# A change to a kernel

A Trainium2 kernel in Tile. Each change is traced through the code before it is run; then its result is given, and at the end why.

## The inputs

From the reference program:

~~~python
D_MODEL = 2048
BATCH = 1
SEQ = 1024
DEPTH = 1
D_MIX = D_MODEL
D_GMLP = D_MIX // 2
D_LRU = D_MIX - D_GMLP
CHUNK = 128
GMLP_HEAD_DIM = 128
N_GMLP_HEADS = D_GMLP // GMLP_HEAD_DIM
LRU_BLOCK = 128
N_LRU_BLOCKS = D_LRU // LRU_BLOCK
CONV_WIDTH = 4
LRU_C = 8.0
D_PLE = 256
EPS = 1e-6
D_IN_PROJ = 3 * D_GMLP + 2 * D_LRU
kernel_name = "hymba_gmlp_rglru_sandwich_ple"
_first_inputs = setup_inputs
_narrow_inputs = setup_inputs
~~~

The reference program's inputs, by name, type and shape:

~~~text
x: float32 [1, 1024, 2048]
p: float32 [1, 1, 1024, 256]
pre_g: float32 [1, 2048]
w_in: float32 [1, 2048, 5120]
gmlp_ln_g: float32 [1, 1024]
gmlp_ln_b: float32 [1, 1024]
gmlp_ws: float32 [1, 8, 128, 128]
gmlp_bs: float32 [1, 8, 128]
conv_w: float32 [1, 4, 1, 1024]
conv_b: float32 [1, 1024]
w_a: float32 [1, 8, 128, 128]
b_a: float32 [1, 8, 128]
w_x: float32 [1, 8, 128, 128]
b_x: float32 [1, 8, 128]
lam: float32 [1, 1024]
gmlp_out_g: float32 [1, 1024]
lru_out_g: float32 [1, 1024]
w_out: float32 [1, 2048, 2048]
post_g: float32 [1, 2048]
w_pe: float32 [1, 256, 2048]
w_pg: float32 [1, 2048, 2048]
~~~

## The kernel

This version passes the check below. Parts that the changes do not touch are left out, as marked.

~~~python
from contextlib import ExitStack
import concourse.bass as bass
import concourse.tile as tile
from concourse import mybir
from concourse.masks import make_identity
from concourse._compat import with_exitstack
F32 = mybir.dt.float32
F32R = mybir.dt.float32r
AF = mybir.ActivationFunctionType
ALU = mybir.AluOpType
P = 128
T = 1024
D = 2048
TH = 512
NH = 8
NC = 4
EPS = 1e-6
N_RAW = 5
N_HL = 3
N_ACT = 32
N_LD = 4
N_H = 8
_COLS = [("pre_g", 16), ("ln_g", 8), ("ln_b", 8), ("conv_w", 32), ("conv_b", 8), ("b_a", 8),
         ("b_x", 8), ("lam", 8), ("gmlp_out_g", 8), ("lru_out_g", 8), ("post_g", 16)]
_OFF = {}
_n = 0
for _name, _w in _COLS:
    _OFF[_name] = _n
    _n += _w
# ... lines 30 to 38 stand in the diff
def block_kernel(ctx: ExitStack, tc: tile.TileContext, xq, pT, w_v, w_l1, w_l2, w_u1, w_u2, w_o1, w_o2, w_g1,
                 w_g2, w_e, wsT, w_ax, cols, bs, outq):
    nc = tc.nc
    cpool = ctx.enter_context(tc.tile_pool(name="const", bufs=1))
    pool = ctx.enter_context(tc.tile_pool(name="work", bufs=1))
    zp = ctx.enter_context(tc.tile_pool(name="zp", bufs=8, space=bass.MemoryType.PSUM))
    dpool = ctx.enter_context(tc.tile_pool(name="spill", bufs=1, space=bass.MemoryType.DRAM))
    HALF = [slice(0, TH), slice(TH, T)]
    load, store = nc.sync, nc.scalar
    def dram(name, *shape):
        return dpool.tile(list(shape), F32, name=name)
    def quarters(name):
# ... lines 51 to 57 stand in the diff
    ones_r = cpool.tile([P, P], F32R, name="ones_r")
    ones = ones_r.bitcast(F32)
    ident = cpool.tile([P, P], F32, name="ident")
    def col(name, i):
        o = _OFF[name] + i
        return cv[:, o:o + 1]
    def t_raw():
        return pool.tile([P, T], F32, tag="raw", bufs=N_RAW, name="w_raw")
    def t_act(name, dtype=F32, shape=(P, 2, TH)):
        return pool.tile(list(shape), dtype, tag="act", bufs=N_ACT, name=name)
    def t_ld(name, shape=(P, 2, TH), dtype=F32):
        return pool.tile(list(shape), dtype, tag="ld", bufs=N_LD, name=name)
    def t_h(name):
        return pool.tile([P, TH], F32, tag="h", bufs=N_H, name=name)
    def psum(name="z"):
        return zp.tile([P, TH], F32, tag="z", name=name)
    def sub(out, a, b, engine=None):
        (engine or nc.vector).tensor_tensor(out=out, in0=a, in1=b, op=ALU.subtract)
    def add(out, a, b, engine=None):
        (engine or nc.vector).tensor_tensor(out=out, in0=a, in1=b, op=ALU.add)
    def mul(out, a, b, engine=None):
        (engine or nc.vector).tensor_tensor(out=out, in0=a, in1=b, op=ALU.mult)
    def copy(out, src):
        nc.scalar.activation(out=out, in_=src, func=AF.Copy)
    def split(hi, lo, src):
        copy(hi, src)
        sub(lo, src, hi.bitcast(F32))
# ... lines 85 to 94 left out
        ps = psum("g")
# ... lines 96 to 103 left out
    def spread(src, dst):
# ... lines 105 to 108 left out
        for r in (hi, lo):
            dgs.append(pool.tile([P, 4, P], F32R, tag="h", bufs=N_H, name="diag"))
# ... lines 111 to 113 left out
        ps = psum("g")
# ... lines 115 to 118 left out
    def add_sq(acc, src, first, tmp=None):
        if first:
            nc.scalar.activation(out=acc, in_=src, func=AF.Square)
        else:
            tmp = t_h("sq") if tmp is None else tmp
            nc.scalar.activation(out=tmp, in_=src, func=AF.Square)
            add(acc, acc, tmp, nc.gpsimd)
    smalls = {}
    def norm(accs, n, s, j, wait):
        yield wait
        small = cpool.tile([P, 4], F32, tag="small", bufs=4, name="small")
        smalls[j] = small
        rms_small(accs, n, small)
        yield 1
# ... lines 133 to 139 stand in the diff
            tc.add_manual_dep(ins.ins, marks[-1].ins.name,
                              mybir.DependencyInfo(mybir.DependencyClass.Sync, mybir.DependencyReason.DATA),
                              reason="load_late")
    def spawn(task):
        wait(task, [0, task])
    def wait(task, entry):
        n = next(task, None)
        if n is not None:
            entry[0] = n
            tasks.append(entry)
    def tick():
        for entry in tasks[:]:
            entry[0] -= 1
            if entry[0] <= 0 and entry in tasks:
                tasks.remove(entry)
                wait(entry[1], entry)
    def has(d, j):
        while j not in d:
            assert tasks, j
            print("forced", j, len(marks))
            tick()
        return d[j]
# ... lines 162 to 168 stand in the diff
        while n < len(steps):
            for m in range(0 if n == 0 else n + W_AHEAD, n + W_AHEAD + 1):
                if m < len(steps):
                    steps[m].hl = steps[m].prep()
            tick()
            for m in range(n, min(n + A_AHEAD + 1, len(steps))):
                if m - n <= steps[m].lead:
# ... lines 176 to 182 stand in the diff
            if steps[n].post is not None:
                steps[n].post()
            n += 1
        while tasks:
            tick()
    def weights(src, start=False):
        raw = t_raw()
        if start:
            for c in HALF:
                load.dma_start(out=raw[:, c], in_=src[:, c])
        else:
            load.dma_start(out=raw, in_=src)
        return raw
    def heads(raw, start=False):
        hl = pool.tile([P, 2, T], F32R, tag="hl", bufs=N_HL, name="w_hl")
        for c in HALF if start else (slice(0, T),):
# ... lines 199 to 208 stand in the diff
            self.made[v, c] = a
        def again(self, d, c):
            t = t_ld("t")
            load_late(t, d[c])
            return t
# ... lines 214 to 239 stand in the diff
                self.put("T4", c, x21)
        def calls(self, v, cs):
            return [lambda v=v, c=c: self.make(v, c) for c in cs]
# ... lines 243 to 249 stand in the diff
            m = 8 // self.n
            def mm(hl):
                pss = get()
                for i in range(m):
                    kp = j * m + i
                    a = [x[:, kp % 2] for x in self.acts.made[v, kp // 2]]
                    for n, (w, x) in enumerate(((0, 0), (1, 0), (0, 1))):
                        for u, ps in enumerate(pss):
                            o = (i * self.n + u) * P
                            ins = nc.tensor.matmul(ps, lhsT=hl[:, w, o:o + P], rhs=a[x],
# ... lines 260 to 263 left out
            return Step(prep, mm, (lambda: [f() for f in post]) if post else None,
                        self.acts.calls(v, range(j * m // 2, (j * m + m + 1) // 2)))
        def bank(self):
            pss = []
            def get():
                if not pss:
                    pss.extend(psum() for _ in range(self.n))
                return pss
# ... lines 272 to 355 stand in the diff
        def p2(self, u, ps):
            self.t[u] = t_h("c11")
            copy(self.t[u], ps)
        def p1(self, u, ps):
            t = self.t[u]
            add(t, t, ps)
            self.done(self.at + u, t)
        def put(self, k, u, ps):
            t = t_h(k)
            copy(t, ps)
            store.dma_start(out=self.d[self.at + u][k], in_=t)
        def u2(self, u, ps):
            self.put("u2", u, ps)
        def u4(self, u, ps):
            self.put("u4", u, ps)
    class Last2:
        def __init__(self, d, at, n, done):
# ... lines 373 to 381 stand in the diff
            self.done(self.at + u, 3, t)
        def p74(self, u, ps):
            t = self.t[u, "u2"]
            add(t, t, ps)
            self.done(self.at + u, 2, t)
        def p3(self, u, ps):
# ... lines 388 to 394 stand in the diff
    store.dma_start(out=cv, in_=cols)
    make_identity(nc, ident)
    nc.vector.tensor_scalar(out=ones_r, in0=ident, scalar1=0.0, scalar2=1.0, op0=ALU.mult, op1=ALU.add)
    cs = cpool.tile([P, 8], F32, name="cs")
    ncs = cpool.tile([P, 8], F32, name="ncs")
    def softplus8():
# ... lines 401 to 447 left out
    def v_pass(j, n):
        pss = []
        def mm(i, c, hl, a):
            if not pss:
                pss.extend(psum() for _ in range(4))
            for e in range(2):
                for m, (x, w) in enumerate(((0, 0), (0, 1), (1, 0))):
                    for b, ps in enumerate(pss):
                        ins = nc.tensor.matmul(ps, lhsT=a[x][:, e, b * P:(b + 1) * P],
                                               rhs=hl[:, w, e * TH:(e + 1) * TH],
                                               start=(i, c, e, m) == (0, 0, 0, 0),
                                               stop=(i, c, e, m) == (1, NC - 1, 1, 2))
                        if (e, m, b) == (0, 0, 0):
                            marks.append(ins)
        def out(b):
            has(rb, j)
            t = t_h("v")
            nc.scalar.activation(out=t, in_=pss[b], func=AF.Gelu_apprx_tanh, scale=smalls[j][:, b:b + 1])
            nc.vector.bn_stats(out=st[:, 4 * j + b, n], in_=t)
            store.dma_start(out=v_d[4 * j + b][:, n], in_=t)
# ... lines 468 to 471 left out
        for i, c in order:
            first = (j, n, i, c) == (0, 0, 0, 0)
            a = []
            def acts(i=i, c=c, a=a):
# ... lines 476 to 481 left out
                elif j == 0:
                    load_x(2 * i + 1, c)
            def post(i=i, c=c):
                if (i, c) == order[-1]:
                    if n == 0:
                        spawn(norm([accx[j][:, 0], accx[j][:, 1]], D, rb, j, 1))
                    spawn(finish())
# ... lines 489 to 496 stand in the diff
        x = xr.pop((q, c))
        for e in range(2):
            nc.vector.scalar_tensor_tensor(out=t[:, e], in0=x[:, e],
                                           scalar=col("pre_g", 8 * (q // 2) + 2 * c + e),
# ... lines 501 to 517 stand in the diff
        ws = t_ld("ws", (P, NH, P))
        load_late(ws, wsT)
        for h in range(NH):
            nc.gpsimd.affine_select(out=ws[:, h], in_=ws[:, h], compare_op=ALU.is_ge, fill=0.0,
                                    base=0, pattern=[[1, P]], channel_multiplier=-1)
        mb = t_ld("mb", (P, NH, P))
        load_late(mb, bs.broadcast_to([P, NH * P]).rearrange("p (h t) -> p h t", h=NH))
# ... lines 525 to 546 left out
        for j in range(2):
            for h in range(NH):
# ... lines 549 to 553 left out
                m = t_h("m")
                nc.vector.scalar_tensor_tensor(
                    out=m.rearrange("p (c t) -> p c t", c=4), in0=ps.rearrange("p (c t) -> p c t", c=4),
                    scalar=col("ln_g", h), in1=mb[:, h].unsqueeze(1).broadcast_to([P, 4, P]),
                    op0=ALU.mult, op1=ALU.add)
# ... lines 559 to 567 stand in the diff
    class Lru:
        def __init__(self, b):
            self.b = b
        def load(self):
            b = self.b
            if b == 0:
                new_acc("b")
            self.xb, self.g = t_act("xb"), t_act("gb")
            load_late(self.xb[:, 0], l_d[b]["c11"])
            load_late(self.xb[:, 1], l_d[b]["u4"])
            load_late(self.g[:, 0], l_d[b]["u2"])
            wg = cpool.tile([P, 2 * P], F32, tag="wg", bufs=1, name="wg")
            load_late(wg, w_ax[b])
            self.wgs = cpool.tile([P, 2, 2 * P], F32R, tag="wgs", bufs=1, name="wgs")
            split(self.wgs[:, 0], self.wgs[:, 1], wg)
        def p7(self, u, ps):
            add(self.g[:, 1], self.xb[:, 1], ps)
        def p74(self, u, ps):
            add(self.g[:, 0], self.g[:, 0], ps)
        def p3(self, u, ps):
            add(self.xb[:, 1], self.xb[:, 1], ps)
            spawn(self.rest())
        def rest(self):
            b, g = self.b, self.g.rearrange("p a b -> p (a b)")
            xb = self.xb.rearrange("p a b -> p (a b)")
            xc = t_act("xc", shape=(P, T))
            cw = [col("conv_w", 4 * b + j) for j in range(4)]
            nc.vector.tensor_scalar(out=xc, in0=xb, scalar1=cw[3], scalar2=col("conv_b", b),
                                    op0=ALU.mult, op1=ALU.add)
            for j in (2, 1, 0):
                n = 3 - j
                nc.vector.scalar_tensor_tensor(out=xc[:, n:], in0=xb[:, :T - n], scalar=cw[j],
# ... lines 600 to 606 stand in the diff
                pss = [psum("g") for _ in HALF]
                for m, (w, x) in enumerate(((wh, xch), (wh, xcl), (wl, xch))):
                    for ps, s in zip(pss, HALF):
                        nc.tensor.matmul(ps, lhsT=w, rhs=x[:, s], start=m == 0, stop=m == 2)
                for ps, s in zip(pss, HALF):
                    nc.scalar.activation(out=dst[:, s], in_=ps, func=AF.Sigmoid, bias=col(bias, b))
            th, q = t_act("th", shape=(P, T)), t_act("q", shape=(P, T))
# ... lines 614 to 628 left out
            if b == NH - 1:
                for j, c in enumerate(HALF):
                    spawn(norm([acc["b"][:, c]], D // 2, s_b, j, 2))
    s_b, s_a, s_o = {}, {}, {}
    def put_u(h, k):
        def f(u, ps):
            t = t_h(k)
            copy(t, ps)
            store.dma_start(out=u_d[h][k], in_=t)
        return f
# ... lines 639 to 663 stand in the diff
            mul(g, g, u)
            mul(m, m, g)
# ... lines 666 to 700 stand in the diff
        normed.add((q, c))
        load_late(t, y_d[q][c])
        i, j = q // 2, q % 2
        s = has(s_b if i else s_a, j)
        for e in range(2):
            nc.vector.scalar_tensor_tensor(out=t[:, e], in0=t[:, e],
                                           scalar=col("lru_out_g" if i else "gmlp_out_g", 2 * c + e),
                                           in1=s, op0=ALU.mult, op1=ALU.mult)
# ... lines 709 to 740 stand in the diff
            t = t_ld("p")
# ... lines 742 to 816 stand in the diff
    import concourse.bacc as bacc
    from concourse.bass_utils import run_bass_kernel_spmd
    f = {k: np.asarray(v) for k, v in inputs.items()}
    def units(n1, n2, k1, k2, sizes):
        tiles = []
        at = 0
        for n in sizes:
# ... lines 824 to 836 left out
    u, v, ga, xb, gb = (w_in[:, 1024 * i:1024 * (i + 1)] for i in range(5))
# ... lines 838 to 841 left out
    o_n = (w_out[:, :1024], w_out[:, 1024:], 0, 1024)
    g_n = (w_pg[:, :1024], w_pg[:, 1024:], 0, 1024)
    cols = {
# ... lines 845 to 849 left out
        "b_a": f["b_a"][0].T,
        "b_x": f["b_x"][0].T,
        "lam": f["lam"][0].reshape(8, P).T,
        "gmlp_out_g": f["gmlp_out_g"][0].reshape(8, P).T,
        "lru_out_g": f["lru_out_g"][0].reshape(8, P).T,
        "post_g": f["post_g"][0].reshape(16, P).T,
    }
    arrays = {
# ... lines 858 to 872 stand in the diff
        "bs": f["gmlp_bs"][0].reshape(1, NH * P),
    }
    arrays = {k: np.ascontiguousarray(v) for k, v in arrays.items()}
    nc = bacc.Bacc("TRN2", target_bir_lowering=False, num_devices=1, dynamic_dma_scratch_size=1024)
    args = [nc.dram_tensor(k, v.shape, mybir.dt.from_np(v.dtype), kind="ExternalInput").ap()
            for k, v in arrays.items()]
    args.append(nc.dram_tensor("outq", (4, NH, P, TH), F32, kind="ExternalOutput").ap())
# ... lines 880 to 884 left out
~~~

## The check

Each version is built for the chip and then run in the instruction-level simulator with its race detector on. The run must end, and the outputs must be finite and agree with the reference within bounds. A version can fail by a data race, a semaphore race, a deadlock, NaN or inf, wrong values, a read of memory that it has not written, or a refusal by the build. The simulator fills memory that was never written with NaN and refuses most reads of bytes that still belong to an earlier tile. Tile gives a tile its slot at its first write; tiles of one tag take their slots in the order in which the code first writes them, while other ready work may be reordered; a deadlock over slots is found when the kernel is built.

## Change 1, to the kernel above

~~~diff
--- before.py
+++ after.py
@@ -30,9 +30,11 @@
 NCOL = _n
 TWOS = (2, 2, 2, 2)
 ONES = (1,) * 8
-SET2 = (2, 1, 1, 1, 1, 2)
-SET2_END = (2, 1, 1, 1, 1, 1, 1)
 PAIRS = ((2, 2), (2, 2))
+SETS = ((2, 2), (1,), (1,), (2,))
+SET1 = (2, 2, 1, 1, 2)
+B1 = (2, 2, 2, 1, 1)
+B2 = (2, 1, 1, 2, 2)
 W_AHEAD = 2
 A_AHEAD = 3
 @with_exitstack
@@ -51,7 +53,6 @@
         return [[dram(f"{name}{q}_{c}", P, 2, TH) for c in range(NC)] for q in range(4)]
     xn_d, y_d, yn_d, o_d, h_d = (quarters(n) for n in ("xn", "y", "yn", "o", "h"))
     m_d = [[dram(f"m{h}_{j}", P, TH) for j in range(2)] for h in range(NH)]
-    pe_d = [dram(f"pe{u}", P, 4, TH) for u in range(NH)]
     def parts(name, n, names):
         return [{k: dram(f"{name}{u}_{k}", P, TH) for k in names} for u in range(n)]
     cv = cpool.tile([P, NCOL], F32, name="cv")
@@ -133,7 +134,7 @@
         dst = pool.tile([P, TH], F32, tag="s", bufs=4, name="s")
         yield from spread(small, dst)
         s[j] = dst
-    marks, steps, tasks = [], [], []
+    marks, steps, tasks, early = [], [], [], {}
     def load_late(out, src):
         ins = load.dma_start(out=out, in_=src)
         if marks:
@@ -162,7 +163,7 @@
     class Step:
         def __init__(self, prep, mm, post=None, acts=()):
             self.prep, self.mm, self.post, self.acts = prep, mm, post, list(acts)
-            self.hl, self.now, self.lead = None, [], A_AHEAD
+            self.hl, self.lead = None, A_AHEAD
             steps.append(self)
     def issue():
         n = 0
@@ -176,7 +177,7 @@
                     for f in steps[m].acts:
                         f()
                     steps[m].acts = ()
-            for f in steps[n].now:
+            for f in early.get(n, ()):
                 f()
             steps[n].mm(steps[n].hl)
             steps[n].hl = None
@@ -199,10 +200,10 @@
             split(hl[:, 0, c], hl[:, 1, c], raw[:, c])
         return hl
     class Acts:
-        def __init__(self, name, fetch, t2_d=None, t1_d=None, made_t=False):
-            self.fetch, self.made, self.made_t = fetch, {}, made_t
-            self.t2_d = t2_d or [dram(f"{name}t2_{c}", P, 2, TH) for c in range(NC)]
-            self.t1_d = t1_d
+        def __init__(self, name, fetch, t_d=None, made_t=False, wide=None, apart=False):
+            self.fetch, self.made, self.made_t, self.apart = fetch, {}, made_t, apart
+            self.wide, self.keep_t1 = wide or t_ld, True
+            self.t1_d, self.t2_d = t_d or [[dram(f"{name}t{n}_{c}", P, 2, TH) for c in range(NC)] for n in (1, 2)]
         def put(self, v, c, src):
             a = t_act("a" + v + "h", F32R), t_act("a" + v + "l", F32R)
             split(a[0], a[1], src)
@@ -214,26 +215,27 @@
         def make(self, v, c):
             if (v, c) in self.made:
                 return
-            if v in ("11", "21"):
-                self.put(v, c, self.fetch({"11": 0, "21": 2}[v], c))
+            if v in ("11", "12", "21") or v == "22" and self.apart:
+                self.put(v, c, self.fetch({"11": 0, "12": 1, "21": 2, "22": 3}[v], c))
+            elif v in ("T1", "T2") and self.made_t:
+                self.put(v, c, self.again(self.t2_d if v == "T2" else self.t1_d, c))
             elif v in ("T1", "T2"):
-                if self.made_t:
-                    self.put(v, c, self.again(self.t2_d if v == "T2" else self.t1_d, c))
-                    return
-                x11, x12 = self.fetch(0, c), self.fetch(1, c)
+                x11, x12 = self.fetch(0, c), self.fetch(1, c, self.wide)
                 sub(x11, x12, x11)
-                x22 = self.fetch(3, c)
-                sub(x22, x22, x11)
-                store.dma_start(out=self.t2_d[c], in_=x22)
-                self.put("T2", c, x22)
-                if self.t1_d is not None:
+                x22 = self.fetch(3, c, self.wide)
+                t2 = t_ld("t2")
+                sub(t2, x22, x11)
+                store.dma_start(out=self.t2_d[c], in_=t2)
+                self.put("T2", c, t2)
+                if self.keep_t1:
                     store.dma_start(out=self.t1_d[c], in_=x11)
                 self.put("T1", c, x11)
             elif v in ("T3", "22"):
                 x12, x22 = self.fetch(1, c), self.fetch(3, c)
                 sub(x12, x22, x12)
                 self.put("T3", c, x12)
-                self.put("22", c, x22)
+                if not self.apart:
+                    self.put("22", c, x22)
             else:
                 x21, t2 = self.fetch(2, c), self.again(self.t2_d, c)
                 sub(x21, x21, t2)
@@ -243,7 +245,7 @@
     class Group:
         def __init__(self, w, n, acts):
             self.w, self.n, self.acts = w, n, acts
-            self.raws = {}
+            self.raws, self.keep, self.s_d = {}, False, None
         def raw(self, q, j):
             return weights(self.w[j, q])
         def step(self, get, v, j, prep, fresh=True, post=None):
@@ -272,84 +274,134 @@
             return get
         def each(self, f, get, last):
             return [lambda u=u: f(u, get()[u]) for u in range(self.n)] if last else []
-        def set1a(self, p1, p2):
+        def set1a(self, p2):
             tiles, end = range(self.n), self.n - 1
             pb = self.bank()
-            self.pa = self.bank()
             for j in tiles:
                 self.step(pb, "21", j, lambda j=j: heads(self.raw(1, j)), True, self.each(p2, pb, j == end))
+        def set1b(self, p1):
+            tiles, end = range(self.n), self.n - 1
+            self.pa = self.bank()
+            def prep(j):
+                raw = self.raw(0, j)
+                if self.keep:
+                    self.raws[0, j] = raw
+                return heads(raw)
             for j in tiles:
-                self.step(self.pa, "11", j, lambda j=j: heads(self.raw(0, j)), True,
+                self.step(self.pa, "11", j, lambda j=j: prep(j), True,
                           self.each(p1, self.pa, j == end))
-        def set1b(self, u2, u4):
-            tiles, end, s1 = range(self.n), self.n - 1, {}
-            def prep_t2(j):
-                a21, a22, a11 = self.raw(2, j), self.raw(3, j), self.raw(0, j)
+        def set1c(self, u2):
+            tiles, end = range(self.n), self.n - 1
+            def prep(j):
+                a11 = self.raws.pop((0, j)) if self.keep else self.raw(0, j)
+                a21, a22 = self.raw(2, j), self.raw(3, j)
                 add(a21, a21, a22)
                 sub(a22, a21, a11)
-                s1[j] = a21
+                if self.s_d is None:
+                    self.raws["s1", j] = a21
+                else:
+                    store.dma_start(out=self.s_d[j], in_=a21)
                 return heads(a22)
             for j in tiles:
-                self.step(self.pa, "T2", j, lambda j=j: prep_t2(j), False, self.each(u2, self.pa, j == end))
+                self.step(self.pa, "T2", j, lambda j=j: prep(j), False, self.each(u2, self.pa, j == end))
+        def set1d(self, u4):
+            tiles, end = range(self.n), self.n - 1
+            def prep(j):
+                return heads(self.raws.pop(("s1", j)) if self.s_d is None else weights(self.s_d[j]))
             for j in tiles:
-                self.step(self.pa, "T1", j, lambda j=j: heads(s1.pop(j)), False,
-                          self.each(u4, self.pa, j == end))
-        def set2(self, p7, p74, p3, late=False):
-            tiles, r = range(self.n), self.raws
-            end = self.n - 1
-            pa, pb = self.bank(), self.bank()
+                self.step(self.pa, "T1", j, lambda j=j: prep(j), False, self.each(u4, self.pa, j == end))
+        def plain(self, v1, v2, second, done):
+            tiles, end = range(self.n), self.n - 1
+            banks = self.bank(), self.bank()
             first = len(steps)
-            def prep_t3(j):
+            for m, (v, k) in enumerate(((v1, second), (v2, 1 - second))):
+                for i in range(2):
+                    for j in tiles:
+                        self.step(banks[i], v, j, lambda q=2 * i + k, j=j: heads(self.raw(q, j)), m == 0,
+                                  self.each(lambda u, ps, i=i: done(i, u, ps), banks[i], m and j == end))
+            return steps[first:]
+        def set2(self, p7, p74, p3, late=True):
+            first = len(steps)
+            self.set2_7(p7)
+            if not late:
+                self.set2_4(p74, False)
+            self.set2_3(p3, late)
+            if late:
+                self.set2_4(p74, True)
+            return steps[first:]
+        def set2_7(self, p7):
+            tiles, end = range(self.n), self.n - 1
+            self.pa = self.bank()
+            def prep(j):
                 a11, a21 = self.raw(0, j), self.raw(2, j)
                 sub(a11, a11, a21)
-                r["s3", j] = a11
+                self.raws["s3", j] = a11
                 return heads(a11)
-            def prep_22(j):
-                a12 = self.raw(1, j)
+            for j in tiles:
+                self.step(self.pa, "T3", j, lambda j=j: prep(j), True, self.each(p7, self.pa, j == end))
+        def s4(self, j, a22):
+            a12 = self.raw(1, j)
+            sub(a12, a12, a22, nc.gpsimd)
+            add(a12, a12, self.raws.pop(("s3", j)))
+            return a12
+        def set2_4(self, p74, late):
+            tiles, end = range(self.n), self.n - 1
+            def prep(j):
                 if late:
-                    r["22", j] = self.raw(3, j)
-                a22 = r["22", j] if late else r.pop(("22", j))
-                sub(a12, a12, a22, nc.gpsimd)
-                add(a12, a12, r.pop(("s3", j)))
-                return heads(a12)
-            def prep_t4(j):
+                    return heads(self.raws.pop(("22", j)))
+                a22 = self.raw(3, j)
+                if self.s_d is None:
+                    self.raws["22", j] = a22
+                else:
+                    store.dma_start(out=self.s_d[j], in_=self.s4(j, a22))
+                return heads(a22)
+            for j in tiles:
+                self.step(self.pa, "T4", j, lambda j=j: prep(j), False, self.each(p74, self.pa, j == end))
+        def set2_3(self, p3, late):
+            tiles, end = range(self.n), self.n - 1
+            pb = self.bank()
+            def prep(j):
                 if late:
-                    return heads(r.pop(("22", j)))
-                r["22", j] = self.raw(3, j)
-                return heads(r["22", j])
-            def t4():
-                for j in tiles:
-                    self.step(pa, "T4", j, lambda j=j: prep_t4(j), False, self.each(p74, pa, j == end))
+                    self.raws["22", j] = self.raw(3, j)
+                    return heads(self.s4(j, self.raws["22", j]))
+                if self.s_d is None:
+                    return heads(self.s4(j, self.raws.pop(("22", j))))
+                return heads(weights(self.s_d[j]))
             for j in tiles:
-                self.step(pa, "T3", j, lambda j=j: prep_t3(j), True, self.each(p7, pa, j == end))
-            if not late:
-                t4()
-            for j in tiles:
-                self.step(pb, "22", j, lambda j=j: prep_22(j), True, self.each(p3, pb, j == end))
-            if late:
-                t4()
-            return steps[first:]
+                self.step(pb, "22", j, lambda j=j: prep(j), True, self.each(p3, pb, j == end))
     def groups(w, sizes, acts):
         at = 0
         for n in sizes:
             yield at, Group(w[at:at + n], n, acts)
             at += n
-    def set1(w, sets, acts, make):
-        at = 0
+    sums = [0]
+    def sum_places(n):
+        sums[0] += 1
+        return [dram(f"s{sums[0]}_{j}", P, T) for j in range(n)]
+    def set1(w, at, sets, acts, make, early_half=False):
         for sizes in sets:
-            first, both = len(steps), []
+            both = []
             for n in sizes:
                 both.append((Group(w[at:at + n], n, acts), make(at, n)))
+                both[-1][0].keep = sizes == (1,)
                 at += n
             for g, f in both:
-                g.set1a(f.p1, f.p2)
+                g.set1a(f.p2)
             for g, f in both:
-                g.set1b(f.u2, f.u4)
-        return steps[first:]
-    def ahead(some, calls):
-        n = -(-len(calls) // len(some))
-        for i, s in enumerate(some):
-            s.now.extend(calls[i * n:(i + 1) * n])
+                g.set1b(f.p1)
+            if early_half and sizes is sets[-1]:
+                for g, f in both:
+                    g.s_d = sum_places(g.n)
+                    g.set1c(f.u2)
+                for g, f in both:
+                    g.set1d(f.u4)
+            else:
+                for g, f in both:
+                    g.set1c(f.u2)
+                    g.set1d(f.u4)
+    def ahead(at, calls):
+        for i, f in enumerate(calls):
+            early.setdefault(at[i * len(at) // len(calls)], []).append(f)
     class First1:
         def __init__(self, d, at, done):
             self.d, self.at, self.done, self.t = d, at, done, {}
@@ -373,9 +425,10 @@
             self.d, self.at, self.n, self.done, self.t = d, at, n, done, {}
         def load(self):
             for u in range(self.n):
-                for k in ("u4", "u2"):
-                    self.t[u, k] = t_h(k)
-                    load_late(self.t[u, k], self.d[self.at + u][k])
+                t = t_act("u42")
+                for i, k in enumerate(("u4", "u2")):
+                    self.t[u, k] = t[:, i]
+                    load_late(t[:, i], self.d[self.at + u][k])
         def p7(self, u, ps):
             t = t_h("c22")
             add(t, self.t[u, "u4"], ps)
@@ -388,7 +441,7 @@
             t = self.t[u, "u4"]
             add(t, t, ps)
             self.done(self.at + u, 1, t)
-        def run(self, group, late=False):
+        def run(self, group, late=True):
             some = group.set2(self.p7, self.p74, self.p3, late)
             some[0].acts.append(self.load)
             return some
@@ -489,8 +542,8 @@
             Step(lambda i=i, c=c, first=first: heads(weights(w_v[c, 2 * n + i], first), first),
                  lambda hl, i=i, c=c, a=a: mm(i, c, hl, a), post, [acts])
         return steps[-len(order):]
-    def fetch_x(q, c):
-        t = t_ld("xn")
+    def fetch_x(q, c, new=t_ld):
+        t = new("xn")
         if (q, c) not in xr:
             load_late(t, xn_d[q][c])
             return t
@@ -501,17 +554,18 @@
                                            in1=has(rb, q % 2), op0=ALU.mult, op1=ALU.mult)
         store.dma_start(out=xn_d[q][c], in_=t)
         return t
-    xt1_d = [dram(f"xt1_{c}", P, 2, TH) for c in range(NC)]
-    ax1 = Acts("x", fetch_x, t1_d=xt1_d)
+    ax1 = Acts("x", fetch_x)
     v_pass(0, 0)
     v_pass(0, 1)
     v_pass(1, 0)
-    some = v_pass(1, 1)
-    some[0].acts.append(softplus8)
-    ahead(some, ax1.calls("11", range(NC)) + ax1.calls("21", range(NC)))
+    first = len(steps)
+    v_pass(1, 1)
+    steps[first].acts.append(softplus8)
+    ahead(range(first, first + 8), ax1.calls("21", range(NC)) + ax1.calls("11", range(NC)))
+    first = len(steps)
     l_d = parts("l", NH, ("c11", "u2", "u4"))
     u_d = parts("u", NH, ("p7", "p74", "p3"))
-    some = set1(w_l1, PAIRS, ax1, lambda at, n: First1(
+    set1(w_l1, 0, SETS, ax1, lambda at, n: First1(
         l_d, at, lambda u, t: store.dma_start(out=l_d[u]["c11"], in_=t)))
     def mixing():
         yield 1
@@ -559,9 +613,11 @@
                 store.dma_start(out=m_d[h][j], in_=m)
                 if h % 2:
                     yield 1
-    ax2 = Acts("x", fetch_x, t2_d=ax1.t2_d)
-    some[7].now.append(lambda: spawn(mixing()))
-    ahead(some[8:], [f for c in range(NC) for f in ax2.calls("T3", [c]) + ax2.calls("22", [c])])
+    ax2 = Acts("x", fetch_x, (ax1.t1_d, ax1.t2_d))
+    ahead(range(first, first + 8, 2), ax1.calls("T2", range(NC)))
+    first = len(steps) - 8
+    ahead([first], [lambda: spawn(mixing())])
+    ahead(range(first + 2, first + 8), ax2.calls("T3", range(NC)))
     acc = {}
     def new_acc(name):
         acc[name] = pool.tile([P, T], F32, tag="acc", bufs=1, name=name)
@@ -600,7 +656,7 @@
                                                in1=xc[:, n:], op0=ALU.mult, op1=ALU.add)
             xch, xcl = t_act("xch", F32R, (P, T)), t_act("xcl", F32R, (P, T))
             split(xch, xcl, xc)
-            yield 3
+            yield 4
             r, i = t_act("r", shape=(P, T)), t_act("i", shape=(P, T))
             for n, (dst, bias) in enumerate(((r, "b_a"), (i, "b_x"))):
                 wh, wl = self.wgs[:, 0, n * P:(n + 1) * P], self.wgs[:, 1, n * P:(n + 1) * P]
@@ -639,25 +695,32 @@
     for at in range(NH + 1):
         if at < NH:
             l = Lru(at)
-            some = Group(w_l2[at:at + 1], 1, ax2).set2(l.p7, l.p74, l.p3, late=at == 0)
+            some = Group(w_l2[at:at + 1], 1, ax2).set2(l.p7, l.p74, l.p3)
             some[0].acts.append(l.load)
         if at > 0:
             some = Group(w_u2[at - 1:at], 1, ax2).set2(*(put_u(at - 1, k) for k in ("p7", "p74", "p3")))
-    ax3 = Acts("x", fetch_x, t2_d=ax1.t2_d, t1_d=xt1_d, made_t=True)
-    ahead(some[1:], ax3.calls("11", range(NC)))
+    ax3 = Acts("x", fetch_x, (ax1.t1_d, ax1.t2_d), made_t=True)
+    ahead(range(len(steps) - 2, len(steps)), ax3.calls("21", range(NC)))
     class LastU:
         def __init__(self, at, n):
             self.at, self.n, self.t = at, n, {}
         def load(self, j):
             for n in range(self.n):
                 h = self.at + n
-                for k in ("p3", "p7") if j else ("p74",):
-                    self.t[n, k] = t_h(k)
-                    load_late(self.t[n, k], u_d[h][k])
-                self.t[n, j] = t_h("m")
-                load_late(self.t[n, j], m_d[h][j])
-        def gated(self, n, j, u, g):
-            h, m = self.at + n, self.t.pop((n, j))
+                if j:
+                    t = t_act("p37")
+                    self.t[n, 1, "u"], self.t[n, 1, "g"] = t[:, 0], t[:, 1]
+                    load_late(t[:, 0], u_d[h]["p3"])
+                    load_late(t[:, 1], u_d[h]["p7"])
+                    self.t[n, 1, "m"] = t_h("m")
+                else:
+                    t = t_act("p74m")
+                    self.t[n, 0, "g"], self.t[n, 0, "m"] = t[:, 0], t[:, 1]
+                    load_late(t[:, 0], u_d[h]["p74"])
+                load_late(self.t[n, j, "m"], m_d[h][j])
+        def gated(self, n, j):
+            h = self.at + n
+            m, u, g = (self.t.pop((n, j, k)) for k in ("m", "u", "g"))
             nc.scalar.activation(out=u, in_=u, func=AF.Gelu_apprx_tanh)
             mul(m, m, u)
             nc.scalar.activation(out=u, in_=g, func=AF.Sigmoid)
@@ -666,35 +729,43 @@
             store.dma_start(out=y_d[j][h // 2][:, h % 2], in_=m)
             if (h, j) == (0, 0):
                 new_acc("a")
-            add_sq(acc["a"][:, HALF[j]], m, h == 0, u)
+            if self.at < NH - 4:
+                add_sq(acc["a"][:, HALF[j]], m, h == 0, u)
+                return
+            nc.scalar.activation(out=u, in_=m, func=AF.Square)
+            if h < NH - 2:
+                add(acc["a"][:, HALF[j]], acc["a"][:, HALF[j]], u)
+                return
+            squares_a[j].append(u)
             if h == NH - 1:
-                spawn(norm([acc["a"][:, HALF[j]]], D // 2, s_a, j, 1))
+                spawn(norm([acc["a"][:, HALF[j]], *squares_a[j]], D // 2, s_a, j, 1))
         def p2(self, n, ps):
-            self.t[n] = t_h("u0")
-            copy(self.t[n], ps)
+            self.t[n, 0, "u"] = t_h("u0")
+            copy(self.t[n, 0, "u"], ps)
         def p1(self, n, ps):
-            add(self.t[n], self.t[n], ps)
+            add(self.t[n, 0, "u"], self.t[n, 0, "u"], ps)
         def u2(self, n, ps):
-            g = self.t.pop((n, "p74"))
+            g = self.t[n, 0, "g"]
             add(g, g, ps)
-            self.gated(n, 0, self.t.pop(n), g)
+            self.gated(n, 0)
         def u4(self, n, ps):
-            u1, g1 = self.t.pop((n, "p3")), self.t.pop((n, "p7"))
-            add(g1, g1, ps)
-            add(u1, u1, ps)
-            self.gated(n, 1, u1, g1)
+            u, g = self.t[n, 1, "u"], self.t[n, 1, "g"]
+            add(g, g, ps)
+            add(u, u, ps)
+            self.gated(n, 1)
+    squares_a = {0: [], 1: []}
     lasts = []
     def last_u(at, n):
         lasts.append(LastU(at, n))
         return lasts[-1]
     first = len(steps)
-    some = set1(w_u1, ((2, 2), (2,), (2,)), ax3, last_u)
-    for l, n in zip(lasts, (8, 12, 20, 28)):
-        for j in range(2):
-            steps[first + n + 2 * j].acts.append(lambda l=l, j=j: l.load(j))
+    set1(w_u1, 0, PAIRS, ax3, last_u, True)
+    for l, ns in zip(lasts, ((8, 10), (12, 14), (24, 28), (26, 30))):
+        for j, n in enumerate(ns):
+            steps[first + n].acts.append(lambda l=l, j=j: l.load(j))
     normed = set()
-    def fetch_y(q, c):
-        t = t_ld("y")
+    def fetch_y(q, c, new=t_ld):
+        t = new("y")
         if (q, c) in normed:
             load_late(t, yn_d[q][c])
             return t
@@ -709,32 +780,84 @@
         store.dma_start(out=yn_d[q][c], in_=t)
         return t
     o_u = parts("ou", NH, ("u2", "u4"))
-    started = set()
-    def done_o(u, q, t, last=None):
+    started, squares = set(), {0: [], 1: []}
+    def done_o(u, q, t):
         store.dma_start(out=o_d[q][u // 2][:, u % 2], in_=t)
         j = q % 2
-        if last is not None:
+        if u >= NH - 2 and q > 0:
             sq = t_h("sq")
             nc.scalar.activation(out=sq, in_=t, func=AF.Square)
-            last.setdefault(j, []).append(sq)
-            if len(last[j]) == (2, 4)[j]:
-                spawn(norm([acc["o"][:, HALF[j]], *last[j]], D, s_o, j, 1))
+            squares[j].append(sq)
+            if len(squares[j]) == 2:
+                spawn(norm([acc["o"][:, HALF[j]], *squares[j]], D, s_o, j, 1))
             return
-        if j not in started and not started:
+        if not started:
             new_acc("o")
         add_sq(acc["o"][:, HALF[j]], t, j not in started)
         started.add(j)
-    ay1 = Acts("y", fetch_y)
-    ahead(some[2:6], ay1.calls("21", range(NC)))
+    def plain_o(j):
+        def done(i, u, ps):
+            t = t_h("o")
+            copy(t, ps)
+            done_o(u, 2 * i + j, t)
+        return done
+    ay1 = Acts("y", fetch_y, wide=t_act)
     first = len(steps)
-    some = set1(w_o1, PAIRS, ay1, lambda at, n: First1(o_u, at, lambda u, t: done_o(u, 0, t)))
-    steps[first + 2].lead = 2
-    ay2 = Acts("y", fetch_y, t2_d=ay1.t2_d)
-    ahead(some[8:], [f for c in range(NC) for f in ay2.calls("T3", [c]) + ay2.calls("22", [c])])
-    last_sq = {}
-    for at, g in groups(w_o2, SET2, ay2):
-        last = last_sq if at + g.n == NH else None
-        some = Last2(o_u, at, g.n, lambda u, q, t, last=last: done_o(u, q, t, last)).run(g, at == 0)
+    ahead(range(first - 4, first), ay1.calls("21", range(NC)))
+    Group(w_o1[0:2], 2, ay1).plain("21", "11", 1, plain_o(0))
+    ahead(range(first + 4, first + 12, 2), ay1.calls("T2", range(NC)))
+    set1(w_o1, 2, SETS[:-1], ay1, lambda at, n: First1(o_u, at, lambda u, t: done_o(u, 0, t)))
+    ay2 = Acts("y", fetch_y, (ay1.t1_d, ay1.t2_d), apart=True)
+    first = len(steps)
+    ahead(range(first - 3, first - 1), ay2.calls("22", range(NC)))
+    ahead(range(first - 1, first + 1), ay2.calls("12", range(NC)))
+    Group(w_o1[0:2], 2, ay2).plain("22", "12", 1, plain_o(1))
+    ahead(range(first + 1, first + 8), ay2.calls("T3", range(NC)) + ay2.calls("T4", range(NC)))
+    for at in (2, 3):
+        Last2(o_u, at, 1, done_o).run(Group(w_o2[at:at + 1], 1, ay2))
+    both = [(Group(w_o2[at:at + 2], 2, ay2), Last2(o_u, at, 2, done_o)) for at in (4, 6)]
+    for g, f in both:
+        n = len(steps)
+        g.s_d = sum_places(2)
+        g.set2_7(f.p7)
+        g.set2_4(f.p74, False)
+        steps[n].acts.append(f.load)
+    for g, f in both:
+        g.set2_3(f.p3, False)
+    normed_h = set()
+    def fetch_h(q, c, new=t_ld):
+        t = new("h")
+        if (q, c) in normed_h:
+            load_late(t, h_d[q][c])
+            return t
+        normed_h.add((q, c))
+        i, j = q // 2, q % 2
+        load_late(t, o_d[q][c])
+        x = t_act("x2")
+        load_late(x, xq[q, c])
+        for e in range(2):
+            nc.vector.scalar_tensor_tensor(out=t[:, e], in0=t[:, e],
+                                           scalar=col("post_g", 8 * i + 2 * c + e),
+                                           in1=has(s_o, j), op0=ALU.mult, op1=ALU.mult)
+        add(t, t, x)
+        store.dma_start(out=h_d[q][c], in_=t)
+        return t
+    z_u = parts("zu", NH, ("c11", "c21", "u2", "u4"))
+    def put_z(u, k, t):
+        store.dma_start(out=z_u[u][k], in_=t)
+    def plain_z(i, u, ps):
+        t = t_h("z")
+        copy(t, ps)
+        put_z(u, ("c11", "c21")[i], t)
+    ah1 = Acts("h", fetch_h, wide=t_act)
+    ah1.keep_t1 = False
+    first = len(steps)
+    ahead(range(first - 2, first + 4), ah1.calls("21", range(NC)) + ah1.calls("11", range(NC)))
+    Group(w_g1[0:2], 2, ah1).plain("21", "11", 1, plain_z)
+    steps[first].lead = 2
+    ahead(range(first + 4, first + 14, 2), ah1.calls("T2", range(NC)))
+    set1(w_g1, 2, SETS[:-1], ah1, lambda at, n: First1(z_u, at, lambda u, t: put_z(u, "c11", t)))
+    ah2 = Acts("h", fetch_h, (ah1.t1_d, ah1.t2_d), apart=True)
     pa = []
     def make_p():
         for k in range(2):
@@ -742,75 +865,73 @@
             load_late(t, pT[k].rearrange("p (j t) -> p j t", j=2))
             pa.append((t_act("pah", F32R), t_act("pal", F32R)))
             split(pa[k][0], pa[k][1], t)
-    some[0].acts.append(make_p)
+    class OutZ(Last2):
+        def __init__(self, at, n):
+            Last2.__init__(self, z_u, at, n, lambda u, q, t: self.out(u - at, q, t))
+            self.h, self.hl, self.e = {}, {}, {}
+        def load_e(self):
+            if not pa:
+                make_p()
+            for u in range(self.n):
+                raw = t_raw()
+                load_late(raw[:, 0:TH], w_e[self.at + u])
+                self.hl[u] = t_act("we", F32R)
+                split(self.hl[u][:, 0], self.hl[u][:, 1], raw[:, 0:TH])
+        def load_h(self, *ks):
+            for u in range(self.n):
+                at = self.at + u
+                for i in range(2):
+                    t = t_ld("hz")
+                    for j in range(2):
+                        load_late(t[:, j], h_d[2 * i + j][at // 2][:, at % 2])
+                        self.h[u, 2 * i + j] = t[:, j]
+                for k in ks:
+                    self.t[u, k] = t_h(k)
+                    load_late(self.t[u, k], z_u[at][k])
+        def product_e(self, q):
+            i, j = q // 2, q % 2
+            for u in range(self.n):
+                ps = self.e[u, q] = psum("e")
+                for k in range(2):
+                    o = (2 * i + k) * P
+                    for n, (w, x) in enumerate(((0, 0), (1, 0), (0, 1))):
+                        nc.tensor.matmul(ps, lhsT=self.hl[u][:, w, o:o + P], rhs=pa[k][x][:, j],
+                                         start=k == 0 and n == 0, stop=k == 1 and n == 2)
+        def out(self, u, q, t, z=None):
+            nc.scalar.activation(out=t, in_=t if z is None else z, func=AF.Sigmoid)
+            mul(t, t, self.e.pop((u, q)))
+            add(t, t, self.h.pop((u, q)))
+            store.dma_start(out=outq[q, self.at + u], in_=t)
+        def old(self, q, k):
+            self.product_e(q)
+            for u in range(self.n):
+                self.out(u, q, self.t.pop((u, k)))
+        def beside(self, step, f):
+            mm = step.mm
+            step.mm = lambda hl: (f(), mm(hl))
+        def run(self, group):
+            some, n = group.set2(self.p7, self.p74, self.p3), self.n
+            some[0].acts.extend((self.load, self.load_e))
+            some[n - 1].acts.append(lambda: self.load_h("c11"))
+            for i, q in enumerate((3, 1, 2)):
+                self.beside(some[(i + 1) * n - 1], lambda q=q: self.product_e(q))
+            self.beside(some[n], lambda: self.old(0, "c11"))
+        def plain(self, i, u, ps):
+            self.out(u, 2 * i + 1, t_h("z"), ps)
     first = len(steps)
-    def mm_e(n, hl):
-        for b in (2 * n, 2 * n + 1):
-            pss = [psum(), psum()]
-            for k in range(2):
-                o = ((b % 4) * 2 + k) * P
-                for i, (w, x) in enumerate(((0, 0), (1, 0), (0, 1))):
-                    for j, ps in enumerate(pss):
-                        ins = nc.tensor.matmul(ps, lhsT=hl[:, w, o:o + P], rhs=pa[k][x][:, j],
-                                               start=k == 0 and i == 0, stop=k == 1 and i == 2)
-                        if (b, k, i, j) == (2 * n, 0, 0, 0):
-                            marks.append(ins)
-            for j, ps in enumerate(pss):
-                t = t_h("pe")
-                copy(t, ps)
-                store.dma_start(out=pe_d[b % 8][:, 2 * (b // 8) + j], in_=t)
-    we = {}
-    def prep_e(n):
-        if n % 2 == 0:
-            we[0] = heads(weights(w_e[n // 2]))
-        return we[0]
-    for n in range(8):
-        Step(lambda n=n: prep_e(n), lambda hl, n=n: mm_e(n, hl))
-    some = steps[first:]
-    normed_h = set()
-    def fetch_h(q, c):
-        t = t_ld("h")
-        if (q, c) in normed_h:
-            load_late(t, h_d[q][c])
-            return t
-        normed_h.add((q, c))
-        i, j = q // 2, q % 2
-        load_late(t, o_d[q][c])
-        for e in range(2):
-            x = t_h("x2")
-            load_late(x, xq[q, c][:, e])
-            nc.vector.scalar_tensor_tensor(out=t[:, e], in0=t[:, e],
-                                           scalar=col("post_g", 8 * i + 2 * c + e),
-                                           in1=has(s_o, j), op0=ALU.mult, op1=ALU.mult)
-            add(t[:, e], t[:, e], x)
-        store.dma_start(out=h_d[q][c], in_=t)
-        return t
-    z_u = parts("zu", NH, ("u2", "u4"))
-    phs = {}
-    def load_ph(u, q):
-        ph = phs[u, q] = t_ld("ph")
-        load_late(ph[:, 0], pe_d[u][:, q])
-        load_late(ph[:, 1], h_d[q][u // 2][:, u % 2])
-    def done_z(u, q, t):
-        ph = phs.pop((u, q))
-        nc.scalar.activation(out=t, in_=t, func=AF.Sigmoid)
-        mul(t, t, ph[:, 0])
-        add(t, t, ph[:, 1])
-        store.dma_start(out=outq[q, u], in_=t)
-    def ph_calls(at, n, q):
-        return [lambda u=u: load_ph(u, q) for u in range(at, at + n)]
-    ah1 = Acts("h", fetch_h)
-    ahead(some[4:], ah1.calls("21", range(NC)) + ah1.calls("11", range(NC)))
-    first = len(steps)
-    some = set1(w_g1, PAIRS, ah1, lambda at, n: First1(z_u, at, lambda u, t: done_z(u, 0, t)))
-    for at, n in ((0, 3), (2, 7), (4, 19), (6, 23)):
-        steps[first + n].acts.extend(ph_calls(at, 2, 0))
-    ah2 = Acts("h", fetch_h, t2_d=ah1.t2_d)
-    ahead(some[8:], [f for c in range(NC) for f in ah2.calls("T3", [c]) + ah2.calls("22", [c])])
-    for at, g in groups(w_g2, SET2_END, ah2):
-        some = Last2(z_u, at, g.n, done_z).run(g, at == 0)
-        for i, q in enumerate((3, 1, 2) if at == 0 else (3, 2, 1)):
-            some[(i + 1) * g.n - 1].acts.extend(ph_calls(at, g.n, q))
+    ahead(range(first - 3, first - 1), ah2.calls("12", range(NC)))
+    ahead(range(first - 1, first + 1), ah2.calls("22", range(NC)))
+    z = OutZ(0, 2)
+    some = Group(w_g1[0:2], 2, ah2).plain("12", "22", 0, z.plain)
+    some[2].acts.append(z.load_e)
+    some[3].acts.append(lambda: z.load_h("c11", "c21"))
+    z.beside(some[4], lambda: z.old(0, "c11"))
+    z.beside(some[5], lambda: z.product_e(1))
+    z.beside(some[6], lambda: z.old(2, "c21"))
+    z.beside(some[7], lambda: z.product_e(3))
+    ahead(range(first + 2, first + 9), ah2.calls("T3", range(NC)) + ah2.calls("T4", range(NC)))
+    for at in range(2, NH):
+        OutZ(at, 1).run(Group(w_g2[at:at + 1], 1, ah2))
     issue()
 def kernel(**inputs):
     import numpy as np
@@ -858,15 +979,15 @@
         "xq": f["x"][0].T.reshape(2, 4, 2, P, 2, TH).transpose(0, 4, 1, 3, 2, 5).reshape(4, 4, P, 2, TH),
         "pT": f["p"][0, 0].T.reshape(2, P, T),
         "w_v": np.stack(wv),
-        "w_l1": units(xb, gb, 0, 1024, TWOS),
+        "w_l1": units(xb, gb, 0, 1024, SET1),
         "w_l2": units(xb, gb, 0, 1024, ONES),
         "w_u1": units(u, ga, 0, 1024, TWOS),
         "w_u2": units(u, ga, 0, 1024, ONES),
-        "w_o1": units(*o_n, TWOS),
-        "w_o2": units(*o_n, SET2),
-        "w_g1": units(*g_n, TWOS),
-        "w_g2": units(*g_n, SET2_END),
-        "w_e": f["w_pe"][0].reshape(2, P, 4, 4, P).transpose(2, 1, 3, 0, 4).reshape(4, P, T),
+        "w_o1": units(*o_n, B1),
+        "w_o2": units(*o_n, B2),
+        "w_g1": units(*g_n, B1),
+        "w_g2": units(*g_n, ONES),
+        "w_e": f["w_pe"][0].reshape(2, P, 2, NH, P).transpose(3, 1, 2, 0, 4).reshape(NH, P, TH),
         "wsT": f["gmlp_ws"][0].transpose(2, 0, 1),
         "w_ax": np.concatenate([f["w_a"][0], f["w_x"][0]], axis=2),
         "cols": np.concatenate([cols[n] for n, _ in _COLS], axis=1),
~~~

### Trace

1. Hunks in order.
 - Constants: SET2 and SET2_END go; SETS, SET1, B1, B2 come in.
 - `pe_d` is removed; `early` replaces `Step.now`.
 - `Acts` gains `wide`, `apart`, `keep_t1`, and views "12" and "22" fetched alone (tags "ld", "act").
 - `Group`: set1a to set1d, `plain`, set2_7, set2_4, set2_3, and sums spilled to DRAM `s_d` (tag "raw", PSUM "z").
 - `Last2.load` moves from "h" to "act".
 - x phase: new `SETS` and new early lists. `Lru.rest` yields 4.
 - `LastU`: pairs in "act", squares kept apart.
 - o phase: `plain` for units 0 and 1, then the new groups.
 - h phase: `fetch_h` with "x2" in "act"; `OutZ` with "hz" tiles in "ld", "we" in "act", "e" in PSUM "z".
 - Host arrays are re-cut to the new sizes.

2. Host layouts. SET1 = (2,2,1,1,2) matches SETS in order: 2+2, 1, 1, 2, eight units. B1 = (2,2,2,1,1) gives `plain` units 0-1, then `set1(w_o1, 2, SETS[:-1], ...)`: (2,2),(1),(1), which is 2..7. B2 = (2,1,1,2,2) gives units 2, 3 single, then 4 and 6 double. `w_e` becomes (NH, P, TH): `reshape(2, P, 2, NH, P).transpose(3, 1, 2, 0, 4)` gives [u][p][i][k][col], and `o = (2 * i + k) * P` reads that order. The counts agree.

3. New view arithmetic. T2 was x22 - (x12 - x11), and `sub(t2, x22, x11)` after `sub(x11, x12, x11)` is the same. `keep_t1 = False` for `ah1`: does anyone read `ah1.t1_d`? `ah2` receives it, but only `made_t` reads T1, and `ah2` has `made_t=False`. It is closed by `elif v in ("T1", "T2") and self.made_t`.

4. `plain` products. "21" with q = 2*i+1, then "11" with q = 2*i, gives A11·x11 + A12·x21 into bank i. For `ah2`, `plain("12", "22", 0, ...)` uses k = 0 with x12, then k = 1 with x22. `fresh` is `m == 0`, so the second half accumulates in the same bank. The finished outputs are q = 1 and q = 3, as `self.out(u, 2 * i + 1, ...)` says.

5. PSUM in the last `plain` group: two banks times two units is 4 "z" tiles. `old(0)` takes 2 and `product_e(1)` 2 more, so 8 of 8. The post of some[5] ends bank 0 and its e tiles. `old(2)` and `product_e(3)` follow with room. No cycle arises from PSUM there.

6. Slots of "ld" in the same group. `N_LD = 4` is unchanged and `t_ld` uses `bufs=N_LD`. `load_h` runs `for u in range(self.n)` and `for i in range(2): t = t_ld("hz")`; with `OutZ(0, 2)` that is four tiles, the whole tag. Question: does any activation that must precede their release need an "ld" slot after them?

7. When is `load_h` called? It is appended to `some[3].acts`, with `first` the index of some[0]. `issue` calls acts for `m` in `range(n, n + A_AHEAD + 1)` with lead 3, so step first+3 is reached at n = first, in the acts loop, which stands before `for f in early.get(n, ()):`. At n = first-1 the range stops at first+2, so it is not called sooner.

8. When are the "22" views made? `ahead(range(first - 1, first + 1), ah2.calls("22", range(NC)))` has two places and four calls. `at[i * 2 // 4]` puts c = 0, 1 at first-1 and c = 2, 3 at `early[first]`. Step some[4] names "22" c = 0, 1 and some[5] names c = 2, 3, but their acts are called only at n = first+1 and first+2. Thus "22" for c = 2 and 3 is made at n = first, after the four "hz" tiles. `make` goes `v == "22" and self.apart` to `self.fetch(3, c)`, which is `fetch_h` with `new=t_ld`. With (3, c) already normed by the T2 step, it is still a `t = new("h")` and a `load_late` into an "ld" tile.

9. Release of the "hz" tiles. Each holds q = 2i in half 0 and q = 2i+1 in half 1; it is freed after both `add(t, t, self.h.pop((u, q)))`.
 - i = 0: q = 0 is read by `old(0, "c11")` beside some[4]; q = 1 is read by `plain(0, u, ps)`.
 - i = 1: q = 2 is read beside some[6]; q = 3 by `plain(1, u, ps)`.
 `plain` is attached through `self.each(..., banks[i], m and j == end)`: for i = 0 that is some[5] (m = 1, j = 1), for i = 1 some[7]. So no "hz" tile is freed before the matmuls of some[5] end.

10. What some[5] reads. With n = 2, `m = 8 // self.n` is 4, `kp = j * m + i` runs 4 to 7 for j = 1, and `kp // 2` is 2 and 3. It reads `made["22", 2]` and `made["22", 3]`, written by `split` from the two "ld" tiles of step 8. Those tiles are first written after all four "hz" tiles, in code order within the tag, and need one of their slots.
 The circle: the fetch of "22" c = 2 waits for an "hz" release; the release waits for the q = 1 add; that add waits for the last matmul of bank 0 in some[5]; the matmul waits for "22" c = 2.

11. Can reordering break it? Other ready work may move, but tiles of one tag take their first writes in code order, so the c = 2 tile cannot precede the "hz" tiles. Could "hz" be delayed on its own? That delays c = 2 as well. Could the adds come from elsewhere? `self.h` is popped only in `out`. Is the fetch perhaps satisfied by an earlier `made` entry? `ah2` is a new `Acts` with an empty `made`, and nothing earlier calls "22" on it for c = 2 or 3. The circle is closed on every schedule.

12. Comparison with single-unit `OutZ`: n = 1 gives two "hz" tiles, leaving two slots; and their T3 and T4 come from the early list. The o-phase `plain` holds no "ld" tiles across steps, since `plain_o` uses only `t_h("o")`. Those do not show the same circle.

13. Remaining places. New operands are legal on the printed lines: `mul(t, t, self.e.pop(...))` has one PSUM input on VectorE, within the one-PSUM-input limit the Trainium skill states on its PSUM page; the GpSimd `sub(a12, a12, a22, nc.gpsimd)` touches SBUF only. `squares_a` holds up to two "h" tiles per half, for a short span. `u42`, `p37`, `p74m` take "act" slots of the usual 4 KiB, so the tag's size is unchanged.

14. Weighing. The arithmetic, layouts and PSUM count hold. The "ld" circle in the `OutZ(0, 2)` group is certain, and arises while slots are allotted, before any simulation. The forecast is that the build finds a deadlock over the four "ld" slots.

Verdict before the run: it deadlocks (chance of passing: 6 in 100).

### Result

The version deadlocked.

~~~text
DeadlockException: Deadlock detected!
Tile h_10432 (needed by I-10433, InstDMACopy from kernel.py::139) is waiting for a slot of tag 'ld' of pool 'work' (bufs=4); all of that tag's slots are held by hz_10412, hz_10415, hz_10422, hz_10425.
Tile w_hl_10793 (needed by I-10794, InstActivation from kernel.py::82) is waiting for a slot of tag 'hl' of pool 'work' (bufs=3); all of that tag's slots are held by w_hl_10550, w_hl_10648, w_hl_10729.
If the tiles on a line above must be live at the same time, raise bufs= for their tag or give some of them another tag.
  line 1001, in kernel: with tile.TileContext(nc) as tc:
~~~

## Trying a fix

Steps 8 to 10 found it: h_10432 is the "22" fetch made after the four holders hz_10412, hz_10415, hz_10422 and hz_10425; w_hl_10793 queues behind the stalled matmuls. The repair must call load_h after early[first], hence from some[4].acts, still before old(0) needs it.

~~~diff
--- before.py
+++ after.py
@@ -925,5 +925,5 @@
     some = Group(w_g1[0:2], 2, ah2).plain("12", "22", 0, z.plain)
     some[2].acts.append(z.load_e)
-    some[3].acts.append(lambda: z.load_h("c11", "c21"))
+    some[4].acts.append(lambda: z.load_h("c11", "c21"))
     z.beside(some[4], lambda: z.old(0, "c11"))
     z.beside(some[5], lambda: z.product_e(1))
~~~

With load_h at n = first+1, every "22" fetch takes its "ld" slot first. The T3 fetches follow and can wait for the "hz" releases, since T3 is first used at first+8. Later, the acts of first+10 make all T4 views at n = first+7, before the next unit's two "hz" tiles at first+8. "act" reaches exactly 32 there, so the remaining risk is a tight tag or values the deadlock hid. Chance of passing: 85 in 100.

The patched version gave wrong values.

~~~text
output 0 (1, 1024, 2048): relative error 1.093e-01 (under 2e-2 is asked for); farthest at (0, 741, 1187): -1146.502685546875 for -986.878662109375
~~~

### A second try, on top of the first

The first cause held and its patch cured the deadlock; the run now shows a second fault that it hid. Position 741 lies in half j = 1. The value is 1.16 times too large, near 1/sqrt(0.75) = 1.155. In done_o, "len(squares[j]) == 2" spawns the norm of half 1 after q = 3 of units 6 and 7 in p7. But j = q % 2 also gives half 1 their q = 1 from p3, and both set2_3 come later. So q = 1 of units 4 to 7, 4 of 16 blocks, misses the sum. Half 0 has only q = 2 there, so its count of 2 is right. The change replaced "(2, 4)[j]"; the repair restores that count. The list squares_a gets one entry per unit and half, so it has no such slip.

~~~diff
--- before.py
+++ after.py
@@ -789,5 +789,5 @@
             nc.scalar.activation(out=sq, in_=t, func=AF.Square)
             squares[j].append(sq)
-            if len(squares[j]) == 2:
+            if len(squares[j]) == (2, 4)[j]:
                 spawn(norm([acc["o"][:, HALF[j]], *squares[j]], D, s_o, j, 1))
             return
~~~

The norm of half 1 now starts after p3 of unit 7, when acc and four squares hold all 16 blocks. Up to four "h" slots of 8 hold squares at once, since the two of half 0 go free with its own norm. The first fetch of half 1 by T2 comes at first+4, after the spawn at first-1, so s_o[1] can be ready or be forced by has. A slot cycle or another wrong value is the remaining risk. Chance of passing: 90 in 100.

The patched version passed the check.

The last run confirms both repairs together; the patched version was not run on a chip. The first try's run shows the circle gone. The two patches cure both faults: `load_h` gives up one step of lead, and the norm of half 1 starts after its last square. That `rms_small` sums every tile it is given rests on lines left out.

"The repair must call load_h after early[first]" is too strong: making every "22" view at `first - 1` would also break the circle. "make all T4 views" is false: c = 0 and 1 come from the early list.

## Why change 1 failed

The rule that decides the deadlock is the one given under the check: tiles of one tag are first written in code order, so a later fetch cannot pass `hz`. Before the change, each call of `ph_calls` asked for at most two "ld" tiles, for one quarter `q` of at most two units.

The second fault follows another rule. Tile keeps a read and a write of the same bytes of a tile in the order that the code gives them. A norm written before the last addends reads an unfinished sum, and with no race: the result is simply wrong. The count `(2, 4)[j]` had held the norm back until the last square.

On a chip. The build stops while the instructions are being ordered, so no program exists and nothing reaches a chip.

On a chip. The build stops while the instructions are being ordered, so no program exists and nothing reaches a chip.

The trace in hindsight. The forecast was right. Steps 6 to 11 decided it, and the message's holder list confirms them.

One clause of step 13 is false: `squares_a` "holds up to two "h" tiles per half". For j = 1, `u` is `t[:, 0]` of a `p37` tile, in "act"; only j = 0 uses `t_h("u0")`.

Step 12's "`plain_o` uses only `t_h("o")`" is false too: through `done_o` it also reaches `add_sq`, which takes `t_h("sq")`, and `new_acc("o")`; none is "ld". Its "T3 and T4 come from the early list" is false for T4 of c = 2 and 3: the acts of the first single unit's T4 step, `first + 10`, are called at n = `first + 7` and make both before their early places. Its "leaving two slots" holds only for one unit by itself: unit 3's `load_h` is called at n = `first + 8`, before the matmuls that free unit 2's two "hz" tiles. No circle follows, since every view is made by then.

Step 4 gives A11·x11 + A12·x21 for bank i; that holds only for i = 0, since i = 1 reads the weights q = 3 and q = 2.

Step 14's "arithmetic ... hold" is false: it passed over the count in `done_o`.

To carry over. When a change holds slots of one tag until later work is done, list every first write of that tag placed after them in issue order, early lists included. Check that the slots left free are enough for those tiles that the release needs, directly or through other work. Where a count starts a reduction, recount the addends for each index, since a deadlock found at build hides a wrong sum.
